# Completion waits around the indirect scatters that place the dense gate table in DRAM

A Trainium2 kernel in raw Bass, reviewed for correctness before it was run.

## The reference

~~~python
import math
import jax, jax.numpy as jnp
from jax import lax
import numpy as np
D_MODEL = 2048
BATCH = 1
SEQ = 512
DEPTH = 1
DEC_BATCH = 8
DEC_SEQ = 8
PAST_LEN = 2048
PAGE_SIZE = 128
ATT_HEADS = 16
ATT_HEAD_DIM = 64
D_ATT = ATT_HEADS * ATT_HEAD_DIM
Q_BLOCK = 128
D_SSM = D_MODEL
SSM_HEAD_DIM = 64
SSM_HEADS = D_SSM // SSM_HEAD_DIM
SSM_GROUPS = 8
SSM_STATE = 128
CONV_WIDTH = 4
CONV_DIM = D_SSM + 2 * SSM_GROUPS * SSM_STATE
SSD_CHUNK = 128
PEER_HEADS = 8
N_KEYS = 128
N_EXPERTS = N_KEYS * N_KEYS
PK_DIM = 256
PK_HALF = PK_DIM // 2
PK_TOPK = 16
PEER_BLOCK = 128
IN_SIZES = (D_ATT, D_ATT, D_ATT, ATT_HEADS, D_SSM, CONV_DIM, SSM_HEADS, D_MODEL, D_MODEL)
N_IN = 3 * D_ATT + ATT_HEADS + D_SSM + CONV_DIM + SSM_HEADS + 2 * D_MODEL
DEEPNORM_ALPHA = (2 * DEPTH) ** 0.25
DEEPNORM_BETA = (8 * DEPTH) ** -0.25
NORM_EPS = 1e-5
CACHE_FORGET_BIAS = 7.0
kernel_name = 'fox_mamba2_peer_hybrid_step'
def layer_norm(x, g, b):
    xf = x.astype(jnp.float32)
    mu = jnp.mean(xf, -1, keepdims=True)
    var = jnp.mean(jnp.square(xf - mu), -1, keepdims=True)
    return ((xf - mu) * lax.rsqrt(var + NORM_EPS)).astype(x.dtype) * g + b
def split_in(u):
    offs, acc = [], 0
    for s in IN_SIZES[:-1]:
        acc += s
        offs.append(acc)
    return jnp.split(u, offs, axis=-1)
def mixer_inputs(x, w_in, b_fgate):
    bsz, l = x.shape[:2]
    q, k, v, fg, z, xbc, dt_raw, ga, gs = split_in(x @ w_in)
    shp = (bsz, l, ATT_HEADS, ATT_HEAD_DIM)
    logf = jax.nn.log_sigmoid(fg.astype(jnp.float32) + b_fgate)
    return q.reshape(shp), k.reshape(shp), v.reshape(shp), logf, z, xbc, dt_raw, ga, gs
def fox_prompt(q, k, v, logf):
    b, s, h, dh = q.shape
    scale = dh ** -0.5
    cum_t = jnp.transpose(lax.cumsum(logf, axis=1), (0, 2, 1))
    kpos = jnp.arange(s)
    def block(i):
        start = i * Q_BLOCK
        qb = lax.dynamic_slice_in_dim(q, start, Q_BLOCK, axis=1)
        cq = lax.dynamic_slice_in_dim(cum_t, start, Q_BLOCK, axis=2)
        logits = jnp.einsum('bqhd,bkhd->bhqk', qb, k).astype(jnp.float32) * scale
        logits = logits + cq[..., :, None] - cum_t[..., None, :]
        qpos = start + jnp.arange(Q_BLOCK)
        logits = jnp.where(kpos[None, :] <= qpos[:, None], logits, -jnp.inf)
        p = jax.nn.softmax(logits, axis=-1).astype(v.dtype)
        return jnp.einsum('bhqk,bkhd->bqhd', p, v)
    out = lax.map(block, jnp.arange(s // Q_BLOCK))
    return jnp.moveaxis(out, 0, 1).reshape(b, s, h, dh)
def fox_sample(q, k, v, logf, k_past, v_past, logf_past):
    l = q.shape[1]
    past = k_past.shape[1]
    scale = q.shape[-1] ** -0.5
    lp32 = logf_past.astype(jnp.float32)
    rev = lax.cumsum(lp32, axis=1, reverse=True) - lp32
    rev_t = jnp.transpose(rev, (0, 2, 1))
    cn_t = jnp.transpose(lax.cumsum(logf, axis=1), (0, 2, 1))
    lg_past = jnp.einsum('bqhd,bkhd->bhqk', q, k_past).astype(jnp.float32) * scale
    lg_past = lg_past + cn_t[..., :, None] + rev_t[..., None, :]
    lg_new = jnp.einsum('bqhd,bkhd->bhqk', q, k).astype(jnp.float32) * scale
    lg_new = lg_new + cn_t[..., :, None] - cn_t[..., None, :]
    causal = jnp.tril(jnp.ones((l, l), dtype=bool))
    lg_new = jnp.where(causal, lg_new, -jnp.inf)
    p = jax.nn.softmax(jnp.concatenate([lg_past, lg_new], axis=-1), axis=-1).astype(v.dtype)
    return (jnp.einsum('bhqk,bkhd->bqhd', p[..., :past], v_past)
            + jnp.einsum('bhqk,bkhd->bqhd', p[..., past:], v))
def causal_conv(xbc, buf, w, b):
    l = xbc.shape[1]
    xp = jnp.concatenate([buf.astype(xbc.dtype), xbc], axis=1)
    y = b
    for j in range(CONV_WIDTH):
        y = y + w[j] * xp[:, j:j + l]
    return jax.nn.silu(y), xp[:, l:]
def ssd(x, dt, a, bm, cm, h0):
    bsz, l = x.shape[:2]
    t = math.gcd(SSD_CHUNK, l)
    nc = l // t
    r = SSM_HEADS // SSM_GROUPS
    xc = (x * dt[..., None]).reshape(bsz, nc, t, SSM_GROUPS, r, SSM_HEAD_DIM)
    cs = lax.cumsum((dt * a).reshape(bsz, nc, t, SSM_GROUPS, r), axis=2)
    bc = bm.reshape(bsz, nc, t, SSM_GROUPS, SSM_STATE)
    cc = cm.reshape(bsz, nc, t, SSM_GROUPS, SSM_STATE)
    seg = cs[:, :, :, None] - cs[:, :, None, :]
    causal = jnp.tril(jnp.ones((t, t), dtype=bool))[:, :, None, None]
    decay = jnp.where(causal, jnp.exp(jnp.where(causal, seg, 0.0)), 0.0)
    cb = jnp.einsum('bctgn,bcsgn->bctsg', cc, bc)
    y_diag = jnp.einsum('bctsg,bctsgr,bcsgrp->bctgrp', cb, decay, xc)
    decay_end = jnp.exp(cs[:, :, -1:] - cs)
    states = jnp.einsum('bcsgn,bcsgr,bcsgrp->bcgrpn', bc, decay_end, xc)
    chunk_decay = jnp.exp(cs[:, :, -1])
    def step(h, inp):
        st, dec = inp
        return h * dec[..., None, None] + st, h
    h0g = h0.reshape(bsz, SSM_GROUPS, r, SSM_HEAD_DIM, SSM_STATE)
    h_fin, h_prev = lax.scan(step, h0g, (jnp.moveaxis(states, 1, 0), jnp.moveaxis(chunk_decay, 1, 0)))
    h_prev = jnp.moveaxis(h_prev, 0, 1)
    y_off = jnp.einsum('bctgn,bcgrpn,bctgr->bctgrp', cc, h_prev, jnp.exp(cs))
    y = (y_diag + y_off).reshape(bsz, l, SSM_HEADS, SSM_HEAD_DIM)
    return y, h_fin.reshape(bsz, SSM_HEADS, SSM_HEAD_DIM, SSM_STATE)
def mamba_branch(z, xbc, dt_raw, conv_buf, h0, conv_w, conv_b, dt_bias, a_log, d_skip, norm_w):
    bsz, l = z.shape[:2]
    xbc, new_buf = causal_conv(xbc, conv_buf, conv_w, conv_b)
    xs, bm, cm = jnp.split(xbc, [D_SSM, D_SSM + SSM_GROUPS * SSM_STATE], axis=-1)
    xs = xs.reshape(bsz, l, SSM_HEADS, SSM_HEAD_DIM)
    dt = jax.nn.softplus(dt_raw.astype(jnp.float32) + dt_bias)
    a = -jnp.exp(a_log.astype(jnp.float32))
    y, h_new = ssd(xs, dt, a, bm.reshape(bsz, l, SSM_GROUPS, SSM_STATE),
                   cm.reshape(bsz, l, SSM_GROUPS, SSM_STATE), h0.astype(jnp.float32))
    y = (y + d_skip[:, None] * xs).reshape(bsz, l, D_SSM) * jax.nn.silu(z)
    yg = y.reshape(bsz, l, SSM_GROUPS, D_SSM // SSM_GROUPS).astype(jnp.float32)
    yg = yg * lax.rsqrt(jnp.mean(jnp.square(yg), -1, keepdims=True) + NORM_EPS)
    return yg.reshape(bsz, l, D_SSM).astype(z.dtype) * norm_w, new_buf, h_new
def merge_branches(x, att, ssm, ga, gs, w_br_att, w_br_ssm, w_out, g, b):
    bsz, l = x.shape[:2]
    mixed = (jax.nn.sigmoid(ga) * (att.reshape(bsz, l, D_ATT) @ w_br_att)
             + jax.nn.sigmoid(gs) * (ssm @ w_br_ssm))
    return layer_norm(DEEPNORM_ALPHA * x + mixed @ w_out, g, b)
def peer(x, w_query, sub_keys, expert_u, expert_v):
    shp = x.shape
    xt = x.reshape(-1, D_MODEL)
    n = xt.shape[0]
    n_pad = -(-n // PEER_BLOCK) * PEER_BLOCK
    xt = jnp.pad(xt, ((0, n_pad - n), (0, 0)))
    def block(xb):
        tn = xb.shape[0]
        q = (xb @ w_query).reshape(tn, PEER_HEADS, 2, PK_HALF)
        s = jnp.einsum('thkd,hknd->thkn', q, sub_keys).astype(jnp.float32)
        top_s, top_i = lax.top_k(s, PK_TOPK)
        cand_s = (top_s[:, :, 0, :, None] + top_s[:, :, 1, None, :]).reshape(tn, PEER_HEADS, PK_TOPK * PK_TOPK)
        cand_i = (top_i[:, :, 0, :, None] * N_KEYS + top_i[:, :, 1, None, :]).reshape(tn, PEER_HEADS, PK_TOPK * PK_TOPK)
        best_s, best_j = lax.top_k(cand_s, PK_TOPK)
        experts = jnp.take_along_axis(cand_i, best_j, axis=-1)
        gates = jax.nn.softmax(best_s, axis=-1).astype(xb.dtype)
        act = jax.nn.gelu(jnp.einsum('thkd,td->thk', expert_u[experts], xb), approximate=False)
        return jnp.einsum('thk,thkd->td', gates * act, expert_v[experts])
    out = lax.map(block, xt.reshape(-1, PEER_BLOCK, D_MODEL))
    return out.reshape(n_pad, D_MODEL)[:n].reshape(shp)
def setup_inputs(seed: int = 0) -> dict:
    key = jax.random.key(seed)
    ks = jax.random.split(key, 32)
    f32 = jnp.float32
    n_pages = PAST_LEN // PAGE_SIZE
    n_pool = (5 * DEC_BATCH * n_pages + 3) // 4
    def nrm(k, shape, s=1.0):
        return s * jax.random.normal(k, shape, f32)
    x_prompt = nrm(ks[0], (BATCH, SEQ, D_MODEL))
    x_sample = nrm(ks[1], (DEC_BATCH, DEC_SEQ, D_MODEL))
    cache_k = nrm(ks[2], (DEPTH, n_pool, PAGE_SIZE, ATT_HEADS, ATT_HEAD_DIM))
    cache_v = nrm(ks[3], (DEPTH, n_pool, PAGE_SIZE, ATT_HEADS, ATT_HEAD_DIM))
    cache_logf = jax.nn.log_sigmoid(CACHE_FORGET_BIAS + nrm(ks[4], (DEPTH, n_pool, PAGE_SIZE, ATT_HEADS), 0.5))
    state_ssm = nrm(ks[5], (DEPTH, DEC_BATCH, SSM_HEADS, SSM_HEAD_DIM, SSM_STATE), 0.1)
    state_conv = nrm(ks[6], (DEPTH, DEC_BATCH, CONV_WIDTH - 1, CONV_DIM))
    page_table = jax.random.permutation(ks[7], n_pool)[: DEC_BATCH * n_pages].reshape(DEC_BATCH, n_pages).astype(jnp.int32)
    w_in = nrm(ks[8], (DEPTH, D_MODEL, N_IN), D_MODEL ** -0.5)
    b_fgate = jax.random.uniform(ks[9], (DEPTH, ATT_HEADS), f32, 1.0, 4.0)
    conv_w = nrm(ks[10], (DEPTH, CONV_WIDTH, CONV_DIM), CONV_WIDTH ** -0.5)
    conv_b = nrm(ks[11], (DEPTH, CONV_DIM), 0.01)
    dt0 = jnp.exp(jax.random.uniform(ks[12], (DEPTH, SSM_HEADS), f32, math.log(1e-3), math.log(1e-1)))
    dt_bias = dt0 + jnp.log(-jnp.expm1(-dt0))
    a_log = jnp.log(jax.random.uniform(ks[13], (DEPTH, SSM_HEADS), f32, 1.0, 16.0))
    d_skip = 1.0 + nrm(ks[14], (DEPTH, SSM_HEADS), 0.1)
    ssm_norm_w = 1.0 + nrm(ks[15], (DEPTH, D_SSM), 0.1)
    w_br_att = nrm(ks[16], (DEPTH, D_ATT, D_MODEL), D_ATT ** -0.5)
    w_br_ssm = nrm(ks[17], (DEPTH, D_SSM, D_MODEL), D_SSM ** -0.5)
    w_out = nrm(ks[18], (DEPTH, D_MODEL, D_MODEL), DEEPNORM_BETA * D_MODEL ** -0.5)
    ln1_g = 1.0 + nrm(ks[19], (DEPTH, D_MODEL), 0.1)
    ln1_b = nrm(ks[20], (DEPTH, D_MODEL), 0.01)
    w_query = nrm(ks[21], (DEPTH, D_MODEL, PEER_HEADS * PK_DIM), D_MODEL ** -0.5)
    sub_keys = nrm(ks[22], (DEPTH, PEER_HEADS, 2, N_KEYS, PK_HALF), PK_HALF ** -0.5)
    expert_u = nrm(ks[23], (DEPTH, N_EXPERTS, D_MODEL), D_MODEL ** -0.5)
    expert_v = nrm(ks[24], (DEPTH, N_EXPERTS, D_MODEL), DEEPNORM_BETA)
    ln2_g = 1.0 + nrm(ks[25], (DEPTH, D_MODEL), 0.1)
    ln2_b = nrm(ks[26], (DEPTH, D_MODEL), 0.01)
    return {'x_prompt': x_prompt, 'x_sample': x_sample, 'cache_k': cache_k, 'cache_v': cache_v,
            'cache_logf': cache_logf, 'state_ssm': state_ssm, 'state_conv': state_conv,
            'page_table': page_table, 'w_in': w_in, 'b_fgate': b_fgate, 'conv_w': conv_w,
            'conv_b': conv_b, 'dt_bias': dt_bias, 'a_log': a_log, 'd_skip': d_skip,
            'ssm_norm_w': ssm_norm_w, 'w_br_att': w_br_att, 'w_br_ssm': w_br_ssm, 'w_out': w_out,
            'ln1_g': ln1_g, 'ln1_b': ln1_b, 'w_query': w_query, 'sub_keys': sub_keys,
            'expert_u': expert_u, 'expert_v': expert_v, 'ln2_g': ln2_g, 'ln2_b': ln2_b}
def reference(x_prompt, x_sample, cache_k, cache_v, cache_logf, state_ssm, state_conv, page_table,
              w_in, b_fgate, conv_w, conv_b, dt_bias, a_log, d_skip, ssm_norm_w,
              w_br_att, w_br_ssm, w_out, ln1_g, ln1_b, w_query, sub_keys, expert_u, expert_v,
              ln2_g, ln2_b):
    n_seq = x_prompt.shape[0]
    dec_b = x_sample.shape[0]
    xp, xs = x_prompt, x_sample
    kp_l, vp_l, fp_l, hp_l, cp_l = [], [], [], [], []
    ks_l, vs_l, fs_l, hs_l, cs_l = [], [], [], [], []
    for i in range(DEPTH):
        ssm_w = (conv_w[i], conv_b[i], dt_bias[i], a_log[i], d_skip[i], ssm_norm_w[i])
        merge_w = (w_br_att[i], w_br_ssm[i], w_out[i], ln1_g[i], ln1_b[i])
        peer_w = (w_query[i], sub_keys[i], expert_u[i], expert_v[i])
        q, k, v, logf, z, xbc, dt_raw, ga, gs = mixer_inputs(xp, w_in[i], b_fgate[i])
        att = fox_prompt(q, k, v, logf)
        buf0 = jnp.zeros((n_seq, CONV_WIDTH - 1, CONV_DIM), xp.dtype)
        h0 = jnp.zeros((n_seq, SSM_HEADS, SSM_HEAD_DIM, SSM_STATE), jnp.float32)
        ssm, conv_new, h_new = mamba_branch(z, xbc, dt_raw, buf0, h0, *ssm_w)
        xp = merge_branches(xp, att, ssm, ga, gs, *merge_w)
        xp = layer_norm(DEEPNORM_ALPHA * xp + peer(xp, *peer_w), ln2_g[i], ln2_b[i])
        kp_l.append(k); vp_l.append(v); fp_l.append(logf); hp_l.append(h_new); cp_l.append(conv_new)
        q, k, v, logf, z, xbc, dt_raw, ga, gs = mixer_inputs(xs, w_in[i], b_fgate[i])
        k_past = cache_k[i][page_table].reshape(dec_b, -1, ATT_HEADS, ATT_HEAD_DIM)
        v_past = cache_v[i][page_table].reshape(dec_b, -1, ATT_HEADS, ATT_HEAD_DIM)
        f_past = cache_logf[i][page_table].reshape(dec_b, -1, ATT_HEADS)
        att = fox_sample(q, k, v, logf, k_past, v_past, f_past)
        ssm, conv_new, h_new = mamba_branch(z, xbc, dt_raw, state_conv[i], state_ssm[i], *ssm_w)
        xs = merge_branches(xs, att, ssm, ga, gs, *merge_w)
        xs = layer_norm(DEEPNORM_ALPHA * xs + peer(xs, *peer_w), ln2_g[i], ln2_b[i])
        ks_l.append(k); vs_l.append(v); fs_l.append(logf); hs_l.append(h_new); cs_l.append(conv_new)
    k_prompt = jnp.stack(kp_l)
    v_prompt = jnp.stack(vp_l)
    logf_prompt = jnp.stack(fp_l)
    ssm_prompt = jnp.stack(hp_l)
    conv_prompt = jnp.stack(cp_l)
    k_sample = jnp.stack(ks_l)
    v_sample = jnp.stack(vs_l)
    logf_sample = jnp.stack(fs_l)
    ssm_sample = jnp.stack(hs_l)
    conv_sample = jnp.stack(cs_l)
    return (xp, xs, k_prompt, v_prompt, logf_prompt, ssm_prompt, conv_prompt,
            k_sample, v_sample, logf_sample, ssm_sample, conv_sample)
_drawn_inputs = setup_inputs
def setup_inputs(seed=0):
    import zlib
    import numpy as np
    out = dict(_drawn_inputs(seed))
    spreads = {}
    factors = {'cache_logf': 165.627, 'conv_b': 3.328, 'ln2_b': 5.813}
    for name, (base, spread) in spreads.items():
        noise = np.random.default_rng([zlib.crc32(name.encode()), seed]).standard_normal(out[name].shape)
        drawn = base * np.exp(spread * noise) if base else spread * noise
        out[name] = __import__('jax').numpy.asarray(drawn.astype(out[name].dtype))
    for name, factor in factors.items():
        out[name] = (out[name] * factor).astype(out[name].dtype)
    return out
~~~

## The kernel before

This version passed the check below.

Parts that the change does not touch are left out, as marked.

~~~python
from contextlib import ExitStack
import concourse.bass as bass
from concourse import mybir
F32 = mybir.dt.float32
F32R = mybir.dt.float32r
I32 = mybir.dt.int32
U32 = mybir.dt.uint32
ALU = mybir.AluOpType
ACT = mybir.ActivationFunctionType
AX = mybir.AxisListType.X
ds = bass.ds
P = 128
D = 2048
KT = D // P
TP, NB, TB = 512, 8, 8
TS = NB * TB
T = TP + TS
HALF = T // 2
AH, DH = 16, 64
DA = AH * DH
SH, SG, SR, SN = 32, 8, 4, 128
PAGES, PAGE = 16, 128
PH, NK, TOPK = 8, 128, 16
PICKS = PH * TOPK
ALPHA = 2.0 ** 0.25
EPS = 1e-5
NEG = -1e30
LOW = -3.0e38
MISC, Q0, K0, X0, B0, C0, Z0, GA0, GS0 = 0, 1, 9, 17, 33, 41, 49, 65, 81
NT = 97
TT = [(i * P, min(P, T - i * P)) for i in range(5)]
class Tools:
# ... lines 33 to 35 left out
    def pool_sem(self, name):
        return self.whole.enter_context(self.nc.semaphore(name))
    def sem(self, name):
        self.sems.append(self.ctx.enter_context(self.nc.semaphore(name)))
# ... lines 40 to 62 left out
class Early:
    def __init__(self, nc, tl, ctx):
        sb = lambda n, s, d=F32: ctx.enter_context(nc.sbuf_tensor(n, s, d))
# ... lines 66 to 76 left out
def project_and_prompt(nc, tl, io, dr, early):
    RING = 4
    VB = KT // 4
    V_ITEMS = 2 * VB
    FIRST = 17
    SLOTS = 20
    STEPS = 16
    QB = TP // P
    KA = DH + 2
    ROUNDS = (NT - FIRST) // SLOTS
    VT = [(t0 if n == P else T - P, P - n) for t0, n in TT]
    item_of = lambda tau: tau if tau == 0 else tau + V_ITEMS
    step_of = lambda t: None if t % 5 == 4 else 4 * (t // 5) + t % 5
    CONV = [t for t in range(SLOTS) if t % 5 in (1, 3)]
    PLAIN = [t for t in range(SLOTS) if t % 5 not in (1, 3)]
    tile_of = lambda r, t: X0 + 8 * r + CONV.index(t) if t in CONV else Z0 + 12 * r + PLAIN.index(t)
    with ExitStack() as ctx:
        sb = lambda n, s, d=F32: ctx.enter_context(nc.sbuf_tensor(n, s, d))
# ... lines 95 to 101 left out
        acc = ctx.enter_context(nc.psum_tensor("a_acc", [P, 8, 512], F32))
# ... lines 103 to 117 left out
        with ExitStack() as c:
            m = c.enter_context(nc.sbuf_tensor("b_m", [64, T], F32))
        o = sb("d_o", [DH, 2, TP])
        with ExitStack() as c:
            pg = c.enter_context(nc.sbuf_tensor("e_pg", [P, NB * PAGES], I32))
            lane = c.enter_context(nc.sbuf_tensor("e_lane", [P, NB * PAGES], I32))
            pf = c.enter_context(nc.sbuf_tensor("e_pf", [P, PAGES], I32))
# ... lines 125 to 689 left out
def mamba_and_samples(nc, tl, io, dr, early):
    FACN = 5 * 3 * SR
    GC = 4
    RK, RV = 6, 8
    HQ = AH * TB
    QS, VS = HQ // 4, DA // 4
    NLOAD = 16 * (1 + 4 + 1)
    CH = [(i * P, P) for i in range(4)] + [(TP, TS)]
    with ExitStack() as ctx:
        sb = lambda n, s, d=F32: ctx.enter_context(nc.sbuf_tensor(n, s, d))
        pb = lambda n, s: ctx.enter_context(nc.psum_tensor(n, s, F32))
# ... lines 701 to 1250 left out
def front(nc, tl, io, dr, kept):
    NTL = D // P
    KA = DA // P
    W = KT * P
    RW = 3
    S = 2 * PH
    M1, M2, O1, Q1 = 0, NTL // 2, NTL // 2 + NTL, NTL // 2 + 3 * NTL
    ITEMS = Q1 + 2 * NTL
    GROUPS = ((0, 1), (2, 3, 4))
    COLS = ((0, 2 * P), (2 * P, T))
    NX1 = COLS[1][1] - COLS[1][0]
    with ExitStack() as ctx:
        place = lambda c, n, s, d=F32: c.enter_context(nc.sbuf_tensor(n, s, d))
# ... lines 1264 to 1297 left out
        acc = ctx.enter_context(nc.psum_tensor("f_acc", [P, 8, 512], F32))
# ... lines 1299 to 1344 left out
        TURN_AT = {i: [i - (O1 + 20)] for i in range(O1 + 20, O1 + 28)}
        SCORES_AT = (Q1 + NTL - 2, Q1 + NTL + 1)
        ROUTE_FROM = Q1 + NTL + 1
# ... lines 1348 to 1841 left out
def peer(nc, tl, io, dr, kept):
    S = 2 * PH
    R = 8
    UN = 16
    ORDER = (0, 4, 1, 2, 3)
    FIN = (0, 4, 3, 1, 2)
    DENSE = (1, 2)
    LATE = 3
    SLOT = {0: 0, 4: 1, LATE: 2}
    ND = 3 * P
    NV = 2 * P
    RV = 4
    NG = NK * NK // (2 * P)
    HP = PICKS // 2
    NE = NK * NK // P
    RU = 6
    SCORES_AT = {1: 0, 2: 3, 3: 6, 4: 11}
    GATE_AT = {0: 1, 1: 3, 2: 5, 3: 8, 4: 14}
    ROUTE_AT = {0: 1, 8: 2, 17: 3, 33: 4}
    GATES_AT = {6: 0, 8: 1, 15: 2, 24: 3, 43: 4}
    SUMS_AT = {16: 0, 25: 1}
    with ExitStack() as ctx:
        sb = lambda n, s, d=F32: ctx.enter_context(nc.sbuf_tensor(n, s, d))
        def over(*named):
            with ExitStack() as c:
                return [c.enter_context(nc.sbuf_tensor(n, sh, d)) for n, sh, d in named]
# ... lines 1868 to 1896 left out
        ps = ctx.enter_context(nc.psum_tensor("i_ps", [P, 8, 512], F32))
# ... lines 1898 to 1916 left out
        row_used = tl.sem("i_row_used")
        placed = tl.pool_sem("i_placed")
        gates_summed = tl.sem("i_gates_summed")
        pick_in = [tl.pool_sem(f"i_pick_in{k}") for k in range(2)]
# ... lines 1921 to 1952 left out
        with nc.Block() as block:
            @block.sync
            def _(sp):
# ... lines 1956 to 1979 left out
                def tiles(lo, hi):
                    for e in range(max(8 * lo, RU), 8 * hi):
                        if e == NE - 6:
                            sp.wait_ge(routed, 4)
                            sp.wait_ge(placed, 16 * 2 * PICKS)
                            for m in range(4):
                                sp.wait_ge(h_stored[m], 16)
# ... lines 1987 to 2237 left out
                        top16(n, wide, 0, 4, bv, bi)
                    if part == 3:
                        top16(n, wide, 4, 8, bv, bi)
                        v.tensor_tensor(gv, bv[0:n, :, :], bv[0:n, :, 0:1].to_broadcast([n, PH, TOPK]), ALU.subtract).then_inc(best, 1)
                    if part == 4:
                        if p == 1:
                            dve.wait_ge(const_in, 16)
                        one_half(n, 0)
                    if part == 5:
                        one_half(n, 1)
                        v.scalar_tensor_tensor(ef[0:n, :], ex[0:n, 0, :], float(NK), ex[0:n, 1, :], ALU.mult, ALU.add)
                        dve.drain()
                        v.tensor_copy(ei[0:n, j, :], ef[0:n, :])
                        if j in DENSE:
                            v.tensor_copy(ed[:, DENSE.index(j), :], ef[:, :])
                        if p >= 2:
                            v.tensor_scalar(hx[0:n, j, :], ef[0:n, :], float(ND if j == LATE else NV), tcol[0:n, j - 1:j], ALU.mult, ALU.add)
                        dve.drain().then_inc(routed, 1)
                    if part == 6:
                        dve.wait_ge(gate_e, p + 1)
                        v.tensor_reduce(sm[0:n, 0, :], gv, AX, ALU.add)
                        dve.drain()
                        v.reciprocal(sm[0:n, 1, :], sm[0:n, 0, :])
                        dve.drain()
                        v.tensor_tensor(gv, gv, sm[0:n, 1, :].unsqueeze(2).to_broadcast([n, PH, TOPK]), ALU.mult)
                        dve.drain().then_inc(gates_out, 1)
                def residual(j, count):
                    if count:
                        dve.wait_ge(x1_in[place[j]], count)
                    v.tensor_copy(acc, rest[j])
                    dve.drain()
                def dot(j, k, m):
                    dve.wait_ge(row_in[m % R], 16 * (m // R + 1))
                    v.tensor_tensor_reduce(row[:, m % R, :], row[:, m % R, :], acc, 1.0, 0.0, ALU.mult, ALU.add,
                                           hs[:, SLOT[j], k:k + 1]).then_inc(row_used, 1)
                def add(j, k):
                    m = first_v[j] + k
                    dve.wait_ge(row_in[m % R], 16 * (m // R + 1))
                    if k == 0:
                        v.tensor_scalar(sums[j], row[:, m % R, :], cf[:, SLOT[j], 0:1], None, ALU.mult).then_inc(row_used, 1)
                    else:
                        v.scalar_tensor_tensor(sums[j], row[:, m % R, :], cf[:, SLOT[j], k:k + 1], sums[j], ALU.mult, ALU.add).then_inc(row_used, 1)
                    dve.drain()
                def coefs(j, a, b, count):
                    dve.wait_ge(gelu_out, count)
                    v.tensor_tensor(cf[:, SLOT[j], a:b], cf[:, SLOT[j], a:b], gt[:, j, a:b], ALU.mult)
                    dve.drain()
                def gate_mul(n):
                    dve.wait_ge(act_g, n + 1)
                    v.tensor_tensor(hb[:, n % 2, :, :], hb[:, n % 2, :, :], wb[:, n % 2, :, :], ALU.mult).then_inc(mul_out, 1)
                def gate_lo(n):
                    dve.wait_ge(gh_out, n + 1)
                    v.tensor_tensor(gl[:, n % 2, :, :], hb[:, n % 2, :, :], gh[:, n % 2, :, :], ALU.subtract).then_inc(gl_out, 1)
                def v_lo(e):
                    dve.wait_ge(vh_out, e + 1)
                    v.tensor_tensor(vl[:, e % 2, :], ut[:, (e + 2) % RV, :], vh[:, e % 2, :], ALU.subtract).then_inc(vl_out, 1)
                def mean(j):
                    n = rows_of(j)
                    dve.drain()
                    v.tensor_scalar(st[0:n, j, 1:2], st[0:n, j, 0:1], -1.0 / D, None, ALU.mult).then_inc(mean_out, 1)
                def finish(j):
                    n = rows_of(j)
                    rr = rest[j][0:n, :]
                    if j == LATE:
                        dve.wait_ge(x1_in[0], 16)
                    if j in (4, 1):
                        dve.wait_ge(x1_in[1], 32 if j == 4 else 48)
                    if j == 2:
                        dve.wait_ge(x1_last, 16)
                    if j in DENSE:
                        dve.wait_ge(tile_done, j)
                    more = {"accum_out": st[0:n, j, 0:1]} if j != 4 else {}
                    v.scalar_tensor_tensor(rr, rr, ALPHA, sums[j][0:n, :], ALU.mult, ALU.add, **more)
                    if j == 4:
                        v.tensor_copy(x1[TS:P, 1, :], acc[TS:P, :]).then_inc(hi_out, 1)
                        dve.drain()
                    else:
                        mean(j)
                def join_halves():
                    rr = x1[0:TS, 1, :]
                    dve.wait_ge(hi_in, 16)
                    v.scalar_tensor_tensor(rr, rr, 1.0, qt[0:TS, :, :].rearrange("p a b -> p (a b)"), ALU.mult, ALU.add,
                                           accum_out=st[0:TS, 4, 0:1]).then_inc(joined, 1)
                    mean(4)
                def variance(j):
                    n, p = rows_of(j), done[j]
                    dve.wait_ge(squares, p + 1)
                    v.tensor_reduce(st[0:n, j, 6:7], st[0:n, j, 2:6], AX, ALU.add)
                    dve.drain()
                    v.tensor_scalar(st[0:n, j, 7:8], st[0:n, j, 6:7], 1.0 / D, EPS, ALU.mult, ALU.add).then_inc(var_out, 1)
                def norm(j, part):
                    n, p = rows_of(j), done[j]
                    rr = rest[j][0:n, :]
                    if part == 0:
                        dve.wait_ge(root_out, p + 1)
                        dve.wait_ge(gb_in, 32)
                        v.reciprocal(st[0:n, j, 9:10], st[0:n, j, 8:9])
                        dve.drain()
                        v.tensor_scalar(rr, rr, st[0:n, j, 1:2], st[0:n, j, 9:10], ALU.add, ALU.mult)
                    if part == 1:
                        v.tensor_tensor(rr, rr, gb[0:n, 0, :], ALU.mult)
                    if part == 2:
                        v.tensor_tensor(rr, rr, gb[0:n, 1, :], ALU.add)
                    dve.drain()
                    if part == 2:
                        dve.sem_inc(normed, 1)
                def sum_gates(i, h):
                    for k in range(TOPK * h, TOPK * h + TOPK):
                        q = k % 4 * PICKS
                        v.scalar_tensor_tensor(junk[:, q:q + PICKS], ed[:, i, :], ed[:, i, k:k + 1], gt[:, DENSE[i], :],
                                               ALU.is_equal, ALU.mult, accum_out=gd[:, i, k:k + 1])
                        if k % 4 == 3:
                            dve.drain()
                    dve.sem_inc(gates_summed, 1)
                def hooks(c):
                    for first, i in SUMS_AT.items():
                        if first <= c < first + PH:
                            sum_gates(i, c - first)
                    for first, p in ROUTE_AT.items():
                        if first <= c < first + 6:
                            route(p, c - first)
                    if c in GATES_AT:
                        route(GATES_AT[c], 6)
                residual(0, 0)
                for c in range(16):
                    for k in range(8):
                        dot(0, 8 * c + k, 8 * c + k)
                    hooks(c)
                dve.drain().then_inc(u_dots, 1)
                residual(4, 32)
                for c in range(16, 24):
                    for k in range(8):
                        dot(4, 8 * (c - 16) + k, 8 * c + k)
                    hooks(c)
                dve.drain().then_inc(u_dots, 1)
                coefs(0, 0, PICKS, 1)
                for c in range(24, 40):
                    for k in range(8):
                        add(0, 8 * (c - 24) + k)
                    hooks(c)
                finish(0)
                dve.wait_ge(moved, 32)
                coefs(4, 0, HP, 2)
                for c in range(40, 48):
                    for k in range(8):
                        add(4, 8 * (c - 40) + k)
                    hooks(c)
                gate_mul(0)
                gate_mul(1)
                finish(4)
                v_lo(0)
                gate_lo(0)
                for e in range(NE):
                    n = e // 2
                    if e + 1 < NE:
                        v_lo(e + 1)
                    if e % 2 == 0 and n + 1 < NG:
                        gate_lo(n + 1)
                    if e % 2 == 1 and n + 2 < NG:
                        gate_mul(n + 2)
                    for k in range(adds_by(e - 1), adds_by(e)):
                        if k % UN == 0:
                            coefs(LATE, k, k + UN, 3 + k // UN)
                        add(LATE, k)
                    if e == 2:
                        variance(0)
                    if e in (4, 5, 6):
                        norm(0, e - 4)
                    if e == 3:
                        join_halves()
                    if e == 8:
                        variance(4)
                    if e in (10, 11, 12):
                        norm(4, e - 10)
                    if e == 120:
                        finish(LATE)
                    if e == 122:
                        variance(LATE)
                    if e in (124, 125, 126):
                        norm(LATE, e - 124)
                for j in DENSE:
                    finish(j)
                for j in DENSE:
                    variance(j)
                for j in DENSE:
                    for part in range(3):
                        norm(j, part)
            @block.gpsimd
            def _(pool):
                def gather(m, table, index):
                    pool.wait_ge(row_used, m + 1)
                    pool.indirect_dma_start(row[:, m % R, :], None, table, bass.IndirectOffsetOnAxis(index, axis=0)
                                            ).then_inc(row_in[m % R], 16)
                def pick(k):
                    pool.indirect_dma_start(hs[:, SLOT[LATE], k:k + 1], None, h_flat,
                                            bass.IndirectOffsetOnAxis(hx[:, LATE, k:k + 1], axis=0)).then_inc(pick_in[k // UN % 2], 16)
                def scatter(s):
                    i, k = s // PICKS, s % PICKS
                    if k % TOPK == 0:
                        pool.wait_ge(gates_summed, s // TOPK + 1)
                        if s > 0:
                            pool.wait_ge(placed, 16 * s)
                    pool.indirect_dma_start(w_flat, bass.IndirectOffsetOnAxis(hx[:, DENSE[i], k:k + 1], axis=0), gd[:, i, k:k + 1], None
                                            ).then_inc(placed, 16)
                def scatters_by(m):
                    return 0 if m < 144 else PICKS * (m - 143) // 88 if m < 232 else min(2 * PICKS, PICKS + m - 231)
                def scatters(m):
                    for s in range(scatters_by(m - 1), scatters_by(m)):
                        scatter(s)
                tl.clear_last(pool)
                for k in range(PICKS):
                    gather(k, io["expert_u"], ei[:, 0, k:k + 1])
                pool.wait_ge(gates_out, 2)
                pool.dma_start(ei[TS:P, 4, 0:HP], ei[0:TS, 4, HP:PICKS]).then_inc(moved, 16)
                pool.dma_start(gt[TS:P, 4, 0:HP], gt[0:TS, 4, HP:PICKS]).then_inc(moved, 16)
                pool.wait_ge(moved, 32)
                for k in range(HP):
                    gather(P + k, io["expert_u"], ei[:, 4, k:k + 1])
                    scatters(P + k)
                for k in range(PICKS):
                    gather(first_v[0] + k, io["expert_v"], ei[:, 0, k:k + 1])
                    scatters(first_v[0] + k)
                for k in range(HP):
                    gather(first_v[4] + k, io["expert_v"], ei[:, 4, k:k + 1])
                    scatters(first_v[4] + k)
                pool.wait_ge(routed, 4)
                for m in range(4):
                    pool.wait_ge(h_stored[m], 16 * (NE // 4))
                for k in range(UN):
                    pick(k)
                for k in range(R):
                    gather(first_v[LATE] + k, io["expert_v"], ei[:, LATE, k:k + 1])
                for k in range(PICKS):
                    if k + UN < PICKS:
                        pick(k + UN)
                    if k >= R:
                        gather(first_v[LATE] + k, io["expert_v"], ei[:, LATE, k:k + 1])
OUTS = {"y": (T, D), "kT_out": (8, P, T), "v_tok": (T, DA), "logfT": (AH, T), "ssm_pT": (SG, P, 2 * P),
        "ssm_sT": (SG, P, NB, 2 * P), "convT": (32, P, 27)}
SCRATCH = {"uT": (NT, P, T), "xcT": (32, P, T), "cum": (AH, T), "ncum": (AH, T), "cs": (SH, T), "facg": (SG, P, 60), "mT": (KT, P, T),
           "attT": (8, P, T), "mixT": (KT, P, T), "x1": (T, D), "x1T": (KT, P, T), "qT": (KT, P, T),
           "Ha": (P // 2, P, 2, 3 * P), "Wd": (P // 2, P, 2, 2 * P)}
def build(nc, io, dr):
    dr = dict(dr)
    dr["v_heads"] = dr["v_tok"].rearrange("t (h d) -> h t d", d=DH)
    dr["attT_heads"] = dr["attT"].rearrange("a (h p) n -> (a h) p n", p=DH)
    whole = ExitStack()
    tl = Tools(nc, whole)
    with ExitStack() as both:
        early = Early(nc, tl, both)
        for stage in (project_and_prompt, mamba_and_samples):
            tl.run(stage, io, dr, early)
    kept = Kept()
    for stage in (front, peer):
        tl.run(stage, io, dr, kept)
    tl.close()
    whole.close()
def kernel(**inputs):
    import numpy as np
    import concourse.bacc as bacc
    from concourse import mybir as mb
    from concourse.bass_utils import run_bass_kernel_spmd as run
    a = {k: np.asarray(v) for k, v in inputs.items()}
    f32 = np.float32
    x = np.concatenate([a["x_prompt"].reshape(TP, D), a["x_sample"].reshape(TS, D)])
    def tiles(w):
        r, c = w.shape
        return w.reshape(r // P, P, c // P, P).transpose(2, 1, 0, 3)
    w_in = a["w_in"][0]
    cut = np.cumsum([0, DA, DA, DA, AH, D, 4096, SH, D, D])
    q, k, v, fg, z, xbc, dt, ga, gs = (w_in[:, cut[i]:cut[i + 1]] for i in range(9))
    zeros = lambda *s: np.zeros(s, f32)
    misc = np.concatenate([fg, zeros(D, 16), dt, zeros(D, 64)], axis=1)
    w_all = np.concatenate([misc, q, k, xbc, z, ga, gs], axis=1)
    pairs = lambda w: w.reshape(SG, 2, P).transpose(0, 2, 1)
    conv_par = np.concatenate([a["conv_w"][0].T, a["conv_b"][0][:, None], a["state_conv"][0].transpose(2, 0, 1).reshape(4096, 3 * NB)],
                              axis=1).reshape(32, P, 5 + 3 * NB)
    group_par = np.concatenate([pairs(np.repeat(a["d_skip"][0], 64)), pairs(a["ssm_norm_w"][0])], axis=2)
    gate_par = zeros(64, 2)
    gate_par[0:AH, 0] = a["b_fgate"][0]
    gate_par[32:64, 0] = a["dt_bias"][0]
    gate_par[32:64, 1] = a["a_log"][0]
    back = lambda c: c[:, ::-1]
    pool = a["cache_k"].shape[1]
    cache_k = back(a["cache_k"][0]).reshape(pool, PAGE, 8, P).transpose(0, 3, 2, 1).reshape(pool * P, DA)
    cache_v = back(a["cache_v"][0]).reshape(pool * PAGE, DA)
    cache_f = back(a["cache_logf"][0]).transpose(0, 2, 1).reshape(pool * AH, PAGE)
    t = np.arange(T)
    reset = np.ones((64, T), f32)
    reset[:, TP::TB] = 0
    reset[32:, 0:TP:P] = 0
    i, j = np.arange(P)[:, None], np.arange(P)[None, :]
    mask_st = np.where(j >= i, 0, NEG).astype(f32)
    i8, j8 = np.arange(TS)[:, None], np.arange(TS)[None, :]
    mask_ss = np.where((j8 >= i8) & (j8 // TB == i8 // TB), 0, NEG).astype(f32)
    mask_qk = np.where(j <= i, 0, NEG).astype(f32)
    mask_new = np.where(np.arange(TB)[None, :] <= (np.arange(P) % TB)[:, None], 0, NEG).astype(f32)
    arrays = {
        "xT": x.T.reshape(KT, P, T).transpose(1, 0, 2), "x_tok": x, "w_in": tiles(w_all),
        "w_v": v.reshape(KT, P, 2, 512).transpose(2, 1, 0, 3), "gate_par": gate_par, "reset": reset,
        "ident": np.eye(P, dtype=f32), "ones": np.ones((P, P), f32), "ones_row": np.ones((1, T), f32),
        "mask_st": mask_st, "mask_ss": mask_ss, "mask_qk": mask_qk, "mask_new": mask_new,
        "seqm": (np.arange(TS)[:, None] // TB == np.arange(NB)[None, :]).astype(f32),
        "sel_hq": (np.arange(P)[:, None, None] == AH * np.arange(NB)[None, :, None] + np.arange(P)[None, None, :] // TB).astype(f32),
        "iota16": np.broadcast_to(np.arange(TOPK, dtype=f32), (P, TOPK)),
        "conv_par": conv_par,
        "group_par": group_par,
        "ssm_old": a["state_ssm"][0].reshape(NB, SG, 2 * P, SN).transpose(1, 3, 0, 2),
        "cache_k": cache_k, "cache_v": cache_v, "cache_f": cache_f, "pages": a["page_table"][:, ::-1],
        "pages_by_head": np.repeat(a["page_table"][:, ::-1], AH, axis=0),
        "w_ba": tiles(a["w_br_att"][0]), "w_bs": tiles(a["w_br_ssm"][0]),
        "w_out": a["w_out"][0].reshape(KT, P, D).transpose(1, 0, 2), "w_query": tiles(a["w_query"][0]),
        "keysT": a["sub_keys"][0].reshape(2 * PH, NK, P).transpose(2, 0, 1),
        "tcol": (np.arange(P)[:, None] + P * np.arange(3)[None, :]).astype(f32),
        "u_tiles": a["expert_u"][0].reshape(P // 2, P, 2, KT, P).transpose(0, 2, 4, 3, 1).reshape(P, P, KT, P),
        "zeros": zeros(1, D),
        "expert_u": a["expert_u"][0], "expert_v": a["expert_v"][0],
        "ln1_g": a["ln1_g"], "ln1_b": a["ln1_b"], "ln2_g": a["ln2_g"], "ln2_b": a["ln2_b"],
    }
    arrays = {n: np.ascontiguousarray(w) for n, w in arrays.items()}
    nc = bacc.Bacc("TRN2", target_bir_lowering=False, num_devices=1)
    io = {n: nc.dram_tensor("in_" + n, w.shape, mb.dt.from_np(w.dtype), kind="ExternalInput").ap() for n, w in arrays.items()}
    dr = {n: nc.dram_tensor("out_" + n, s, F32, kind="ExternalOutput").ap() for n, s in OUTS.items()}
    dr.update({n: nc.dram_tensor("tmp_" + n, s, F32, kind="Internal").ap() for n, s in SCRATCH.items()})
    build(nc, io, dr)
    r = run(nc, [{"in_" + n: w for n, w in arrays.items()}], core_ids=[0]).results[0]
    o = {n: np.asarray(r["out_" + n]) for n in OUTS}
    kk = o["kT_out"].reshape(DA, T).T
    vv, lf = o["v_tok"], o["logfT"].T
    ssm_p = o["ssm_pT"].transpose(0, 2, 1).reshape(1, 1, SH, 64, SN)
    ssm_s = o["ssm_sT"].transpose(2, 0, 3, 1).reshape(1, NB, SH, 64, SN)
    conv = o["convT"].reshape(4096, 27).T
    c = np.ascontiguousarray
    return (c(o["y"][:TP].reshape(1, TP, D)), c(o["y"][TP:].reshape(NB, TB, D)),
            c(kk[:TP].reshape(1, 1, TP, AH, DH)), c(vv[:TP].reshape(1, 1, TP, AH, DH)), c(lf[:TP].reshape(1, 1, TP, AH)),
            c(ssm_p), c(conv[:3].reshape(1, 1, 3, 4096)),
            c(kk[TP:].reshape(1, NB, TB, AH, DH)), c(vv[TP:].reshape(1, NB, TB, AH, DH)), c(lf[TP:].reshape(1, NB, TB, AH)),
            c(ssm_s), c(conv[3:].reshape(1, NB, 3, 4096)))
~~~

## The change

The scatters write summed gates for token tiles 1 and 2 into the DRAM table `Wd`, one pick column at a time, interleaved with the expert-row gathers on the GpSimd queue. The change lets the queue issue scatters back to back instead of pausing at each head until all earlier ones have landed. Repeated experts of a token carry the same summed gate, so the order of their writes does not matter to the value. The sync engine still waits for all 256 scatters before it loads the table.

~~~diff
--- before.py
+++ after.py
@@ -2434,10 +2434,8 @@
                 def scatter(s):
                     i, k = s // PICKS, s % PICKS
                     if k % TOPK == 0:
                         pool.wait_ge(gates_summed, s // TOPK + 1)
-                        if s > 0:
-                            pool.wait_ge(placed, 16 * s)
                     pool.indirect_dma_start(w_flat, bass.IndirectOffsetOnAxis(hx[:, DENSE[i], k:k + 1], axis=0), gd[:, i, k:k + 1], None
                                             ).then_inc(placed, 16)
                 def scatters_by(m):
                     return 0 if m < 144 else PICKS * (m - 143) // 88 if m < 232 else min(2 * PICKS, PICKS + m - 231)
~~~

## The check

The check is the build for the chip, then a run in the instruction-level simulator with its race detector on. The run must end, and the outputs must be finite and agree with the reference within bounds. The ways it can end:

A. it passes
B. a data race: two accesses to the same memory (SBUF, PSUM or DRAM) that nothing orders, a PSUM bank conflict among them
C. a semaphore race: a wait that different increments can meet, or an increment or clear that is not ordered with a wait and can change what the wait sees
D. deadlock or hang: instructions wait on each other for ever, whether the build finds the cycle, the simulator stops, or the run times out
E. NaN or inf turns up in an output or on the way
F. wrong values: finite, but they differ from the reference by more than the check allows
G. a read of memory that was never written or still holds another tile's data, or an access out of bounds
H. the build refuses the kernel: no space, an operand or instruction that the hardware rules do not allow, or a check of the builder such as low-precision accumulation
I. the chip stops the program with an error

## The review, before the run

The diff touches only `scatter`. Before it, each group of `TOPK` = 16 scatters began with `pool.wait_ge(placed, 16 * s)`, so every scatter of earlier heads had landed. Now only `gates_summed` gates each group.

**Counts.** `scatters_by(m)` is 0 below m = 144. It reaches PICKS * 88 // 88 = 128 at m = 231 and grows by one per gather from m = 232, so it is 256 at m = 359. The loops that call `scatters` run from m = 128 to m = 383, so all 256 scatters are issued. They add 256 * 16 = 4096, exactly what `sp.wait_ge(placed, 16 * 2 * PICKS)` wants. That value is the total, so no subset of the increments can meet the wait early. Removing a wait cannot add a deadlock. The `gates_summed` waits reach 16, and `sum_gates` increments 2 * 8 = 16 times.

**Reader of `Wd`.** The wait for all 4096 on SP, at `e == NE - 6`, stands ahead of the later tile loads. Write-before-read on the table is kept in the code shown.

**Sources.** `gd` and `hx` for tiles 1 and 2 are produced on DVE. The drains and `dve.sem_inc(gates_summed, 1)` put them before the scatter that uses them. Each tile has its own `gd[:, i, ...]` and `hx[:, DENSE[i], ...]`, and no rewrite of these appears in the shown code. Allocations made through `over` are hidden, but nothing shown uses the intermediate `placed` values to license a reuse.

**Indices.** The index is expert * 256 + token column, at most 16383 * 256 + 255, which is below 2^24 and exact in fp32. Within one scatter the 128 partitions have different `tcol` values, so one DMA has no repeated destination. Tiles 1 and 2 use disjoint columns.

**Write against write, across scatters.** This place deserves the least trust. Scatter k writes, for each token, the address of that token's k-th pick. The 16 picks of one head are distinct key pairs and so distinct experts. The 16 scatters of one group therefore touch disjoint words and need no order among themselves.

Picks of different heads may name the same expert. `sum_gates` exists for that case: it compares `ed[:, i, :]` with `ed[:, i, k:k+1]` over all 128 picks and stores the sum for every copy. Two scatters from different heads then write the same four bytes.

The case is common. A token has 128 * 127 / 2 − 8 * 120 = 7168 cross-head pairs. Over 16384 experts, if picks are about uniform, that is about 0.44 coincidences per token, or roughly 110 across the 256 dense tokens.

The old wait sat exactly on the head boundary, the only boundary at which addresses can repeat inside a tile. Without it, nothing orders those writes. `gates_summed` orders DVE before the scatter, not scatter against scatter. The `row_used` wait in `gather` follows other DMAs' completions. The Trainium skill's page on DMA says that DMAs on the same queue or engine are not ordered in their writes and that the completion semaphore is the ordering available.

**Values.** The duplicate sums run over the same operands in the same order, so both writes carry the same bits. The result would be right in either order, and wrong numbers or NaN are unlikely. A detector of unordered accesses, however, does not excuse equal values.

**Doubt.** The earlier version passed with 16 unordered scatters into one tensor. The detector therefore does not treat each scatter as a write to the whole table with no queue order. It either resolves real addresses, which now collide, or treats the queue as ordered, or skips indirect destinations. In the last two cases this version passes. The placement of the old wait at the head boundary favours real addresses.

Chances: A 0.27, B 0.67, C 0.02, D 0.01, E 0.005, F 0.01, G 0.005, H 0.005, I 0.005.

Forecast: B

## The result

The version failed with a data race.

~~~text
RaceCondition: Single-core race (core 0)
WRITE(tmp_Wd) without proper synchronization with prior op WRITE(tmp_Wd) that updates i_placed to 1744, but this WRITE only waited on i_placed >= 1648 since its last clear or decrement (8 increments before that are not counted). Both are SDMA packets (numbered per (queue, engine) ring, over the whole run, in the order their producers registered them): prior is packet #811 on SWDGE queue 0 (qPoolDynamic) engine 1; current is packet #823 on SWDGE queue 0 (qPoolDynamic) engine 1: same ring (engine 1), but no packet from #811 up to (not including) #823 carries DMB or WB, and a bit on the later pac [cut]
Prior Instruction I-36239 :  PL DMACopy out=[dt.float32@tmp_Wd_set:[[1, 4194304], [1, 1]]] in=[dt.float32@i_gd_set+108:[[256, 128], [1, 1]], dt.int32@i_hx_set+236:[[640, 128], [1, 1]], R[Pool_last_index_36237]] queue=qPoolDynamic mode=Copy oob_is_err=True cce_op=AluOpType.bypass single_packet=False ant_dge_precooked=False  update:S[i_placed]+=16
Current Instruction I-36281 :  PL DMACopy out=[dt.float32@tmp_Wd_set:[[1, 4194304], [1, 1]]] in=[dt.float32@i_gd_set+115:[[256, 128], [1, 1]], dt.int32@i_hx_set+243:[[640, 128], [1, 1]], R[Pool_last_index_36279]] queue=qPoolDynamic mode=Copy oob_is_err=True cce_op=AluOpType.bypass single_packet=False ant_dge_precooked=False  update:S[i_placed]+=16
~~~

## The repair

A later version passed the same check. Against the failing version:

~~~diff
--- before.py
+++ after.py
@@ -2429,22 +2429,28 @@
                     pool.indirect_dma_start(row[:, m % R, :], None, table, bass.IndirectOffsetOnAxis(index, axis=0)
                                             ).then_inc(row_in[m % R], 16)
                 def pick(k):
                     pool.indirect_dma_start(hs[:, SLOT[LATE], k:k + 1], None, h_flat,
                                             bass.IndirectOffsetOnAxis(hx[:, LATE, k:k + 1], axis=0)).then_inc(pick_in[k // UN % 2], 16)
                 def scatter(s):
                     i, k = s // PICKS, s % PICKS
                     if k % TOPK == 0:
                         pool.wait_ge(gates_summed, s // TOPK + 1)
+                        if s > 0:
+                            pool.wait_ge(placed, 16 * s)
                     pool.indirect_dma_start(w_flat, bass.IndirectOffsetOnAxis(hx[:, DENSE[i], k:k + 1], axis=0), gd[:, i, k:k + 1], None
                                             ).then_inc(placed, 16)
                 def scatters_by(m):
-                    return 0 if m < 144 else PICKS * (m - 143) // 88 if m < 232 else min(2 * PICKS, PICKS + m - 231)
+                    if m < 144:
+                        return 0
+                    first, every = (144, 11) if m < 232 else (232, 16)
+                    h, at = divmod(m - first, every)
+                    return min(2 * PICKS, (0 if m < 232 else PICKS) + TOPK * h + min(TOPK, 4 * (at + 1)))
                 def scatters(m):
                     for s in range(scatters_by(m - 1), scatters_by(m)):
                         scatter(s)
                 tl.clear_last(pool)
                 for k in range(PICKS):
                     gather(k, io["expert_u"], ei[:, 0, k:k + 1])
                 pool.wait_ge(gates_out, 2)
                 pool.dma_start(ei[TS:P, 4, 0:HP], ei[0:TS, 4, HP:PICKS]).then_inc(moved, 16)
                 pool.dma_start(gt[TS:P, 4, 0:HP], gt[0:TS, 4, HP:PICKS]).then_inc(moved, 16)
~~~

## Which parts matter

Each of these was run through the same check:

- only the part of the repair at lines 2438 to 2438 (from `pool.indirect_dma_start(w_flat, bass.IndirectOffsetOnAxis(hx[:, DENSE[`) of the failing version: passed the check
- only the part of the repair at lines 2441 to 2441 (from `return 0 if m < 144 else PICKS * (m - 143) // 88 if m < 232 else min(2`) of the failing version: passed the check

## Why

The fault is the loss of `pool.wait_ge(placed, 16 * s)` at each head's first scatter. Picks of different heads may name the same expert for one token. `hx` then holds the same index, and two scatters write the same word of `Wd`. `sum_gates` makes their values equal but does not order the writes.

The message names the pair. `i_gd_set+108` is i = 0, k = 108, so s = 108, and 16 * 109 = 1744 is the count printed for the prior write. `i_gd_set+115` is s = 115. These are position 12 of head 6 and position 3 of head 7 in token tile 1. The `hx` offsets agree: 128 + 108 = 236 and 128 + 115 = 243.

The figure 1648 is not an explicit wait on `placed`, since that wait is gone. It follows from the row ring.

- In the failing schedule, `scatters_by(217)` = 107 and `scatters_by(218)` = 109, so s = 108 is issued after gather 218. `scatters_by(222)` = 114 and `scatters_by(223)` = 116, so s = 115 is issued after gather 223.
- Gather 223 waits for `row_used` of 224. If 8 = `R` counts are given at the start (that line is left out), DVE has used row 215, so gather 215 had landed on all 16 engines.
- The Trainium skill's page "DMA: Bandwidth & Descriptors" says that a semaphore increment lands only after every earlier write of its SDMA engine. So the scatters issued before gather 215 had landed: `scatters_by(214)` = 103, and 16 * 103 = 1648.

The packet numbers agree. After s = 108 come gathers 219 to 223 and scatters 109 to 115, twelve DMAs, and 811 + 12 = 823. Both writes sit on one ring, but ring order does not order their completion, and the message finds no barrier bit between them.

In the repair, the restored wait removes the fault. For head 7 it demands 16 * 112 = 1792 before s = 112, above 1744. It orders every head after all earlier heads. Scatters inside one head need no order, because a head's 16 picks are distinct. The run with this line alone passed. This is a cure and not a silencing, and it is the code of the version that passed before the change.

The new `scatters_by` alone also passed, so for this check either part is enough. It issues a head as four scatters after each of four gathers, and starts a new head every 11 gathers for tile 1 and every 16 for tile 2. By the row-ring argument, issuing gather m proves that `scatters_by(m - 9)` scatters have landed. For tile 2 the whole previous head has then landed before the next begins.

For tile 1 it falls one gather short. Head 7 would begin after gather 221, which proves `scatters_by(212)` = 108 scatters, a count of 1728. Positions 12 to 15 of a head against positions 0 to 3 of the next stay unproven, and the reported pair lies in that remainder.

So the spacing greatly shrinks the unordered window, but the lines shown do not prove that it closes it. Why the detector was silent in that run is not settled. The wait is the part to rely on. With both parts present, the spacing affects when scatters are issued and is not needed for order.

The evidence also leaves open the remark about 8 uncounted increments, and the end of the message, which is cut.

## On a chip

The missing order is real on a chip: the Trainium skill's page "DMA: Bandwidth & Descriptors" says that DMAs on one engine and queue are not ordered in their writes. Harm to the values looks unlikely, because `sum_gates` adds the same operands in the same order for every copy of an expert, so both writes carry the same bits. This rests on the code; no chip run is shown.

## The review in hindsight

The forecast and the cause were right. The deciding step was seeing that the old wait "sat exactly on the head boundary, the only boundary at which addresses can repeat inside a tile", and then not letting equal values excuse unordered writes. Reading the earlier pass, which had no wait on `placed` among the 16 scatters of a head, as a sign that real addresses are compared also fits the result.

One step was too strong: "Without it, nothing orders those writes", with `row_used` set aside because it "follows other DMAs' completions". A gather's completion semaphore also covers earlier scatters on the same engines. If the left-out start count of `row_used` is 8, `R = 8` together with `scatters_by` shows that at most about a dozen recent scatters stay unordered, 103 to 114 at s = 115. So the estimate of roughly 110 coincidences counts many pairs that the row ring already orders. Working that window out beforehand, under the same assumption, would have given the bound of 1648 for s = 115 and a better estimate of how many conflicts remained.

## What to carry to other kernels

When a completion wait between indirect DMA writes is removed, ask whether two of them can name the same address with the real indices; one queue or ring does not order their writes, and equal values did not excuse the pair here. Check whether the wait sits on the boundary where addresses can first repeat. Then count what other waits prove through later DMAs on the same engines, to the exact trip: a schedule that passes one run may still leave a few pairs unproven, while a wait on the writes' own semaphore for the full count of every write issued so far covers those writes.
